# Attention pipeline: block output accumulator alternated over two PSUM banks, with query splitting and softmax denominator work moved to other steps

A Trainium2 kernel in raw Bass, reviewed for correctness before it was run.

## The reference

~~~python
import numpy as np
import jax
import jax.numpy as jnp
from jax import lax
D_MODEL = 1024
BATCH = 1
SEQ = 512
DEPTH = 2
GRID_W = 64
CTX_LEN = 256
HEAD_DIM = 64
MIX_WIDTH = D_MODEL
ATT_WIDTH = MIX_WIDTH // 2
RET_WIDTH = MIX_WIDTH // 4
FOURIER_WIDTH = MIX_WIDTH - ATT_WIDTH - RET_WIDTH
ATT_Q_HEADS = ATT_WIDTH // HEAD_DIM
ATT_KV_HEADS = ATT_Q_HEADS // 4
ATT_GROUP = ATT_Q_HEADS // ATT_KV_HEADS
KV_WIDTH = ATT_KV_HEADS * HEAD_DIM
WINDOW = 128
BLOCK = 128
RET_HEADS = RET_WIDTH // HEAD_DIM
RET_CHUNK = 128
FOURIER_GROUPS = 4
FOURIER_DIM = FOURIER_WIDTH // FOURIER_GROUPS
PROJ_SIZES = (ATT_WIDTH, KV_WIDTH, KV_WIDTH, RET_WIDTH, RET_WIDTH, RET_WIDTH, RET_WIDTH, RET_WIDTH, FOURIER_WIDTH)
PROJ_WIDTH = ATT_WIDTH + 2 * KV_WIDTH + 5 * RET_WIDTH + FOURIER_WIDTH
D_FF = 4 * D_MODEL
N_MOD = 6
ROPE_BASE = 10000.0
EPS = 1e-6
NEG_INF = -1e30
kernel_name = 'hybrid_parallel_heads_dit_block'
def rms_norm(x, g):
    xf = x.astype(jnp.float32)
    y = xf * lax.rsqrt(jnp.mean(xf * xf, axis=-1, keepdims=True) + EPS)
    return (y * g.astype(jnp.float32)).astype(x.dtype)
def modulate(x, g, shift, scale):
    return rms_norm(x, g) * (1 + scale) + shift
def rope_table(pos, dim):
    half = dim // 2
    freqs = ROPE_BASE ** (-jnp.arange(half, dtype=jnp.float32) / half)
    ang = pos.astype(jnp.float32)[:, None] * freqs[None, :]
    return jnp.cos(ang)[:, None, :], jnp.sin(ang)[:, None, :]
def rope_rotate(x, cos, sin):
    cos = cos.astype(x.dtype)
    sin = sin.astype(x.dtype)
    x1, x2 = jnp.split(x, 2, axis=-1)
    return jnp.concatenate([x1 * cos - x2 * sin, x2 * cos + x1 * sin], axis=-1)
def axial_rope(x, row_tab, col_tab):
    xr, xc = jnp.split(x, 2, axis=-1)
    return jnp.concatenate([rope_rotate(xr, *row_tab), rope_rotate(xc, *col_tab)], axis=-1)
def split_heads(t, n_heads):
    return t.reshape(t.shape[0], t.shape[1], n_heads, -1)
def split_proj(p):
    offsets = np.cumsum(PROJ_SIZES)[:-1].tolist()
    return jnp.split(p, offsets, axis=-1)
def window_attention_latent(q, k, v, k_ctx, v_ctx, sink):
    b, s, _, d = q.shape
    nb = s // BLOCK
    lc = k_ctx.shape[1]
    qb = q.reshape(b, nb, BLOCK, ATT_KV_HEADS, ATT_GROUP, d)
    def band(t):
        tp = jnp.pad(t, ((0, 0), (BLOCK, BLOCK), (0, 0), (0, 0))).reshape(b, nb + 2, BLOCK, ATT_KV_HEADS, d)
        return jnp.concatenate([tp[:, :-2], tp[:, 1:-1], tp[:, 2:]], axis=2)
    kb, vb = band(k), band(v)
    scale = d ** -0.5
    s_band = jnp.einsum('bnqhgd,bnkhd->bnhgqk', qb, kb).astype(jnp.float32) * scale
    s_ctx = jnp.einsum('bnqhgd,bkhd->bnhgqk', qb, k_ctx).astype(jnp.float32) * scale
    qi = jnp.arange(BLOCK)
    kj = jnp.arange(3 * BLOCK)
    kpos = jnp.arange(nb)[:, None] * BLOCK - BLOCK + kj[None, :]
    in_window = jnp.abs(kj[None, :] - BLOCK - qi[:, None]) <= WINDOW
    valid = in_window[None] & ((kpos >= 0) & (kpos < s))[:, None, :]
    s_band = jnp.where(valid[None, :, None, None], s_band, NEG_INF)
    s_sink = jnp.broadcast_to(
        sink.astype(jnp.float32).reshape(1, 1, ATT_KV_HEADS, ATT_GROUP, 1, 1), s_band.shape[:-1] + (1,))
    p = jax.nn.softmax(jnp.concatenate([s_band, s_ctx, s_sink], axis=-1), axis=-1)
    p_band = p[..., :3 * BLOCK].astype(v.dtype)
    p_ctx = p[..., 3 * BLOCK:3 * BLOCK + lc].astype(v.dtype)
    o = (jnp.einsum('bnhgqk,bnkhd->bnqhgd', p_band, vb)
         + jnp.einsum('bnhgqk,bkhd->bnqhgd', p_ctx, v_ctx))
    return o.reshape(b, s, ATT_Q_HEADS * d)
def context_attention(q, k, v, sink):
    b, l, _, d = q.shape
    qg = q.reshape(b, l, ATT_KV_HEADS, ATT_GROUP, d)
    s = jnp.einsum('bqhgd,bkhd->bhgqk', qg, k).astype(jnp.float32) * d ** -0.5
    s_sink = jnp.broadcast_to(
        sink.astype(jnp.float32).reshape(1, ATT_KV_HEADS, ATT_GROUP, 1, 1), s.shape[:-1] + (1,))
    p = jax.nn.softmax(jnp.concatenate([s, s_sink], axis=-1), axis=-1)
    o = jnp.einsum('bhgqk,bkhd->bqhgd', p[..., :l].astype(v.dtype), v)
    return o.reshape(b, l, ATT_Q_HEADS * d)
def retention_scan(q, k, v, log_gamma, state0):
    b, l, h, _ = q.shape
    n = l // RET_CHUNK
    idx = jnp.arange(RET_CHUNK, dtype=jnp.float32)
    diff = idx[:, None] - idx[None, :]
    inner_decay = jnp.where(diff[None] >= 0,
                            jnp.exp(jnp.maximum(diff, 0.0)[None] * log_gamma[:, None, None]), 0.0)
    xi = jnp.exp((idx[:, None] + 1.0) * log_gamma[None, :])
    zeta = jnp.exp((RET_CHUNK - 1.0 - idx)[:, None] * log_gamma[None, :])
    chunk_decay = jnp.exp(RET_CHUNK * log_gamma)
    def to_chunks(t):
        return t.reshape(b, n, RET_CHUNK, h, t.shape[-1]).swapaxes(0, 1)
    def step(state, inp):
        qc, kc, vc = inp
        sc = jnp.einsum('bihd,bjhd->bhij', qc, kc) * inner_decay[None]
        inner = jnp.einsum('bhij,bjhe->bihe', sc, vc)
        cross = jnp.einsum('bihd,bhde->bihe', qc, state) * xi[None, :, :, None]
        new_state = (state * chunk_decay[None, :, None, None]
                     + jnp.einsum('bjhd,bjhe->bhde', kc * zeta[None, :, :, None], vc))
        return new_state, inner + cross
    final, out = lax.scan(step, state0, (to_chunks(q), to_chunks(k), to_chunks(v)))
    return out.swapaxes(0, 1).reshape(b, l, h, v.shape[-1]), final
def head_group_norm(o, g):
    mu = jnp.mean(o, axis=-1, keepdims=True)
    var = jnp.mean(jnp.square(o - mu), axis=-1, keepdims=True)
    y = (o - mu) * lax.rsqrt(var + EPS)
    return y.reshape(o.shape[0], o.shape[1], -1) * g.astype(jnp.float32)
def fourier_mix(u, w):
    b, l, _ = u.shape
    uf = u.astype(jnp.float32).reshape(b, l, FOURIER_GROUPS, FOURIER_DIM)
    y = jnp.fft.fft2(uf, axes=(1, 3), norm='ortho').real
    return jnp.einsum('blgc,gcd->blgd', y, w.astype(jnp.float32)).reshape(b, l, FOURIER_WIDTH).astype(u.dtype)
def sq_relu_mlp(h, w1, w2):
    return jnp.square(jax.nn.relu(h @ w1)) @ w2
def token_mixers(a_lat, a_ctx, w_in, w_out, q_g, k_g, sink, decay_logit, gn_g, four_w,
                 row_tab, col_tab, t_tab, need_ctx):
    aq, ak, av, rq, rk, rv, rgf, rgb, fu = split_proj(a_lat @ w_in)
    cq, ck, cv, crq, crk, crv, crgf, crgb, cfu = split_proj(a_ctx @ w_in)
    q = axial_rope(rms_norm(split_heads(aq, ATT_Q_HEADS), q_g), row_tab, col_tab)
    k = axial_rope(rms_norm(split_heads(ak, ATT_KV_HEADS), k_g), row_tab, col_tab)
    v = split_heads(av, ATT_KV_HEADS)
    kc = rms_norm(split_heads(ck, ATT_KV_HEADS), k_g)
    vc = split_heads(cv, ATT_KV_HEADS)
    att_lat = window_attention_latent(q, k, v, kc, vc, sink)
    log_gamma = -jax.nn.softplus(-decay_logit.astype(jnp.float32))
    def ret_qkv(tq, tk, tv):
        return (split_heads(tq, RET_HEADS).astype(jnp.float32),
                split_heads(tk, RET_HEADS).astype(jnp.float32) * HEAD_DIM ** -0.5,
                split_heads(tv, RET_HEADS).astype(jnp.float32))
    lq, lk, lv = ret_qkv(rq, rk, rv)
    lq = rope_rotate(lq, *t_tab)
    lk = rope_rotate(lk, *t_tab)
    xq, xk, xv = ret_qkv(crq, crk, crv)
    zero = jnp.zeros((a_lat.shape[0], RET_HEADS, HEAD_DIM, HEAD_DIM), jnp.float32)
    def flip(t):
        return jnp.flip(t, axis=1)
    oc_f, st_f = retention_scan(xq, xk, xv, log_gamma[0], zero)
    oc_b, st_b = retention_scan(flip(xq), flip(xk), flip(xv), log_gamma[1], zero)
    ol_f, _ = retention_scan(lq, lk, lv, log_gamma[0], st_f)
    ol_b, _ = retention_scan(flip(lq), flip(lk), flip(lv), log_gamma[1], st_b)
    def ret_out(o_f, o_b, gf, gb):
        y = (head_group_norm(o_f, gn_g) * jax.nn.silu(gf.astype(jnp.float32))
             + head_group_norm(o_b, gn_g) * jax.nn.silu(gb.astype(jnp.float32)))
        return y.astype(gf.dtype)
    ret_lat = ret_out(ol_f, flip(ol_b), rgf, rgb)
    four_lat = fourier_mix(fu, four_w)
    m_lat = jnp.concatenate([att_lat, ret_lat, four_lat], axis=-1) @ w_out
    if not need_ctx:
        return m_lat, None
    qc = rms_norm(split_heads(cq, ATT_Q_HEADS), q_g)
    att_ctx = context_attention(qc, kc, vc, sink)
    ret_ctx = ret_out(oc_f, flip(oc_b), crgf, crgb)
    four_ctx = fourier_mix(cfu, four_w)
    m_ctx = jnp.concatenate([att_ctx, ret_ctx, four_ctx], axis=-1) @ w_out
    return m_lat, m_ctx
def setup_inputs(seed: int = 0) -> dict:
    key = jax.random.key(seed)
    ks = jax.random.split(key, 20)
    f32 = jnp.float32
    def nrm(k, shape, scale):
        return jax.random.normal(k, shape, f32) * scale
    base_logit = jnp.asarray(np.log(2.0 ** (5 + np.arange(RET_HEADS)) - 1.0), f32)
    return {
        'x': nrm(ks[0], (BATCH, SEQ, D_MODEL), 1.0),
        'c': nrm(ks[1], (BATCH, D_MODEL), 1.0),
        'ctx': nrm(ks[2], (BATCH, CTX_LEN, D_MODEL), 1.0),
        'c_ctx': nrm(ks[3], (D_MODEL,), 1.0),
        'w_mod': nrm(ks[4], (DEPTH, D_MODEL, N_MOD * D_MODEL), 0.5 * D_MODEL ** -0.5),
        'b_mod': nrm(ks[5], (DEPTH, N_MOD * D_MODEL), 0.01),
        'norm1_g': 1.0 + nrm(ks[6], (DEPTH, D_MODEL), 0.01),
        'norm2_g': 1.0 + nrm(ks[7], (DEPTH, D_MODEL), 0.01),
        'w_in': nrm(ks[8], (DEPTH, D_MODEL, PROJ_WIDTH), D_MODEL ** -0.5),
        'w_out': nrm(ks[9], (DEPTH, MIX_WIDTH, D_MODEL), MIX_WIDTH ** -0.5),
        'q_norm_g': 1.0 + nrm(ks[10], (DEPTH, HEAD_DIM), 0.01),
        'k_norm_g': 1.0 + nrm(ks[11], (DEPTH, HEAD_DIM), 0.01),
        'attn_sink': nrm(ks[12], (DEPTH, ATT_Q_HEADS), 0.5),
        'ret_decay_logit': base_logit[None, None, :] + nrm(ks[13], (DEPTH, 2, RET_HEADS), 0.1),
        'ret_gn_g': 1.0 + nrm(ks[14], (DEPTH, RET_WIDTH), 0.01),
        'fourier_w': nrm(ks[15], (DEPTH, FOURIER_GROUPS, FOURIER_DIM, FOURIER_DIM), FOURIER_DIM ** -0.5),
        'w_ff1': nrm(ks[16], (DEPTH, D_MODEL, D_FF), D_MODEL ** -0.5),
        'w_ff2': nrm(ks[17], (DEPTH, D_FF, D_MODEL), D_FF ** -0.5),
    }
def reference(x, c, ctx, c_ctx, w_mod, b_mod, norm1_g, norm2_g, w_in, w_out, q_norm_g, k_norm_g,
              attn_sink, ret_decay_logit, ret_gn_g, fourier_w, w_ff1, w_ff2):
    s = x.shape[1]
    rows = s // GRID_W
    rr, cc = jnp.meshgrid(jnp.arange(rows), jnp.arange(GRID_W), indexing='ij')
    row_tab = rope_table(rr.reshape(-1), HEAD_DIM // 2)
    col_tab = rope_table(cc.reshape(-1), HEAD_DIM // 2)
    t_tab = rope_table(jnp.arange(s), HEAD_DIM)
    silu_c = jax.nn.silu(c)
    silu_cc = jax.nn.silu(c_ctx)
    h = ctx
    for l in range(DEPTH):
        need_ctx = l < DEPTH - 1
        mod_lat = jnp.split((silu_c @ w_mod[l] + b_mod[l])[:, None, :], N_MOD, axis=-1)
        mod_ctx = jnp.split((silu_cc @ w_mod[l] + b_mod[l])[None, None, :], N_MOD, axis=-1)
        a_lat = modulate(x, norm1_g[l], mod_lat[0], mod_lat[1])
        a_ctx = modulate(h, norm1_g[l], mod_ctx[0], mod_ctx[1])
        m_lat, m_ctx = token_mixers(a_lat, a_ctx, w_in[l], w_out[l], q_norm_g[l], k_norm_g[l], attn_sink[l],
                                    ret_decay_logit[l], ret_gn_g[l], fourier_w[l],
                                    row_tab, col_tab, t_tab, need_ctx)
        x = x + mod_lat[2] * m_lat
        x = x + mod_lat[5] * sq_relu_mlp(modulate(x, norm2_g[l], mod_lat[3], mod_lat[4]), w_ff1[l], w_ff2[l])
        if need_ctx:
            h = h + mod_ctx[2] * m_ctx
            h = h + mod_ctx[5] * sq_relu_mlp(modulate(h, norm2_g[l], mod_ctx[3], mod_ctx[4]), w_ff1[l], w_ff2[l])
    return x
_drawn_inputs = setup_inputs
def setup_inputs(seed=0):
    import zlib
    import numpy as np
    out = dict(_drawn_inputs(seed))
    spreads = {}
    factors = {'norm1_g': 8.0,
     'norm2_g': 8.0,
     'q_norm_g': 8.0,
     'k_norm_g': 8.0,
     'attn_sink': 8.0,
     'ret_gn_g': 8.0}
    for name, (base, spread) in spreads.items():
        noise = np.random.default_rng([zlib.crc32(name.encode()), seed]).standard_normal(out[name].shape)
        drawn = base * np.exp(spread * noise) if base else spread * noise
        out[name] = jnp.asarray(drawn.astype(out[name].dtype))
    for name, factor in factors.items():
        out[name] = (out[name] * factor).astype(out[name].dtype)
    return out
~~~

## The kernel before

This version passed the check below.

Parts that the change does not touch are left out, as marked.

~~~python
import concourse.bass as bass
from concourse import mybir
from contextlib import ExitStack
P = 128
D, DEPTH, LAT, CTX = 1024, 2, 512, 256
KT = D // P
NT, NL = (LAT + CTX) // P, LAT // P
COLS = LAT + CTX
HD = 64
PROJ = 2304
GROUPS = [(0, 512), (512, 512), (1024, 512), (1536, 512), (2048, 256)]
DFF = 4096
CHUNK = 4
NCHUNK = DFF // P // CHUNK
UE = 1024
UP, UO, UF = 18, 8, 64
UL = UP + UO + UF
NMOD = 48
MCH = 512
NST = 5
EPS = 1e-6
WARM = 16
T_ID, T_MPREV, T_MNEXT, T_ROPE = 0, 128, 256, 384
T_TMP = T_ROPE + NL * 256
TMP_DPOS, TMP_DNEG, TMP_MPOS, TMP_MNEG, TMP_C, TMP_S, TMP_IDX, TMP_XI = 0, 128, 256, 384, 512, 640, 768, 772
TMP_W = TMP_XI + 2 * P
TABLE = T_TMP + TMP_W
# ... lines 28 to 35 left out
def build(nc, a):
    fp32, f32r, bf16 = mybir.dt.float32, mybir.dt.float32r, mybir.dt.bfloat16
    ALU, ACT, AX = mybir.AluOpType, mybir.ActivationFunctionType, mybir.AxisListType.X
    stack = ExitStack()
    def sb(name, shape, dt=fp32):
        return stack.enter_context(nc.sbuf_tensor(name, shape, dt))
    def overlay(*plans):
        got = []
        for n, plan in enumerate(plans):
            inner = ExitStack()
            target = stack if n == len(plans) - 1 else inner
            got.append([target.enter_context(nc.sbuf_tensor(*p)) for p in plan])
            inner.close()
        return got
    X = sb("X", [P, KT, COLS])
# ... lines 51 to 63 left out
    PG = [Pq, Pk, Pr, Pg, Pu]
# ... lines 65 to 84 left out
    WCS = sb("WCS", [P, 2, 2, P])
# ... lines 86 to 96 left out
    XQ = sb("XQ", [P, 2, 2, P])
    lgp = sb("lgp", [P, 2, 2])
    ZE = sb("ZE", [P, 2, 4])
    CD = sb("CD", [P, 2, 2])
# ... lines 101 to 110 left out
    def pb(name, n):
        return stack.enter_context(nc.psum_tensor(name, [P, n], fp32))
# ... lines 113 to 123 left out
    S = {n: stack.enter_context(nc.semaphore(n)) for n in names}
    raw_in = [stack.enter_context(nc.semaphore(f"raw_in{i}")) for i in range(2)]
    mod_in = [stack.enter_context(nc.semaphore(f"mod_in{i}")) for i in range(2)]
    modst_in = [stack.enter_context(nc.semaphore(f"modst_in{i}")) for i in range(NST)]
# ... lines 128 to 132 left out
    TT = [NT, NL]
    CW = [COLS, LAT]
    SPLITS = [[(0, 512), (512, 256)], [(0, 512)]]
    MOD1 = 53
    DFT_FIRST = [48, 101]
    HPOS = [0, 2, 1, 3]
    LT = UO + 32 + 64
# ... lines 140 to 142 left out
    TR_FIRST = [0, len(trs[0])]
    WALK = [[4, 5, 0, 1, 2, 3], [5, 4, 3, 2, 1, 0]]
    ITEMS = []
# ... lines 146 to 149 left out
    ITEM_FIRST = [0, 8 * TT[0]]
# ... lines 151 to 170 left out
    NST_E = 2 * (NT - 1)
    Q_TR = [TR_FIRST[l] + TT[l] + 3 for l in range(DEPTH)]
# ... lines 173 to 303 left out
    def _(pool):
# ... lines 305 to 307 left out
        def low_parts(u0, u1):
            with pool.Fori(u0 // 2, u1 // 2) as i:
                for s in range(2):
                    pool.wait_ge(S["hi_done"], i * 2 + s + 1)
                    nc.gpsimd.tensor_tensor(Wlo[:, s, :], raw[:, s, :], Whi[:, s, :], ALU.subtract).then_inc(S["lo_done"], 1)
        def norm(n, cols):
            for j in range(1, KT, 2):
                pool.wait_ge(S["a_hi"], 8 * n + j + 1)
                nc.gpsimd.tensor_tensor(Alo[:, j, 0:cols], norm_at(j)[:, 0:cols], Ahi[:, j, 0:cols], ALU.subtract).then_inc(S["a_lo_odd"], 1)
        low_parts(0, 2)
        for l in range(DEPTH):
# ... lines 319 to 322 left out
            for j in range(NT - 1):
                for d in range(2):
# ... lines 325 to 330 left out
                    nc.gpsimd.tensor_tensor(kz_at(e).rearrange("p (h d) -> p h d", h=4), Pr[:, t, 0:256].rearrange("p (h d) -> p h d", h=4),
                                            ZE[:, d, :].unsqueeze(2).to_broadcast([P, 4, HD]), ALU.mult).then_inc(S["kz_ready"], 1)
            def decayed_queries(t):
                if t >= 2:
# ... lines 335 to 349 left out
            for g in range(2):
                if g:
                    pool.wait_ge(S["kl_ready"], 2 * l + 1)
                q = slice(64 * g, 64 * g + 64)
                nc.gpsimd.tensor_tensor(kl[q, :], kT[q, :], kh[q, g, :], ALU.subtract).then_inc(S["kl_ready"], 1)
            pool.wait_ge(S["kl_ready"], 2 * l + 2)
            for t in range(TT[l]):
# ... lines 357 to 365 left out
    def _(act):
        def hi(slot, round_, sem, value):
            act.wait_ge(raw_in[slot], round_ * 16 + 16)
            if sem is not None:
                act.wait_ge(S[sem], value)
            nc.scalar.activation(Whi[:, slot, :], raw[:, slot, :], ACT.Copy).then_inc(S["hi_done"], 1)
        def hi_static(u):
            if u < DEPTH * UL:
# ... lines 374 to 420 left out
        for m in range(KT):
            act.wait_ge(S["xT_ready"], m + 1)
            nc.scalar.activation(X[:, m, :], pair[m % 2][:, 0:COLS], ACT.Copy).then_inc(S["x_ready"], 1)
            if m:
                stat_squares(0, m - 1, COLS, S["x_ready"], m)
# ... lines 426 to 428 left out
        for l in range(DEPTH):
# ... lines 430 to 432 left out
            for u in range(UP):
                last_of_group = (u % 4 == 3) if u < 16 else (u == 17)
                if last_of_group:
# ... lines 436 to 438 left out
                    for j, (gg, t, w) in enumerate(tiles):
# ... lines 440 to 447 left out
                        if g == 2:
                            nc.scalar.activation(dst[:, 0:256], src[:, 0:256], ACT.Copy, scale=HD ** -0.5).then_inc(S["p_ready"], 1)
                            nc.scalar.activation(dst[:, 256:512], src[:, 256:512], ACT.Copy).then_inc(S["p_ready"], 1)
                        else:
                            nc.scalar.activation(dst, src, ACT.Silu if g == 3 else ACT.Copy).then_inc(S["p_ready"], 1)
                hi_static(u0 + u + 2)
                if u == 0:
# ... lines 455 to 460 left out
            for j, (kind, i) in enumerate(trs[l]):
                act.wait_ge(S["tr_ready"], TR_FIRST[l] + j + 1)
                src = pair[(TR_FIRST[l] + j) % 2]
                if kind == "q":
                    dst, src = qT[:, :, i * P:(i + 1) * P], src[:, 0:512].rearrange("p (a b) -> p a b", a=4)
                elif kind == "k":
                    dst, src = kT[:, :], src[:, 0:COLS]
                else:
                    dst, src = (rqT if kind == "rq" else rkT)[:, i, 0:CW[l]], src[:, 0:CW[l]]
                nc.scalar.activation(dst, src, ACT.Copy).then_inc(S["tr_evac"], 1)
            act.wait_ge(S["mod_used"], DFT_FIRST[l] + NL)
            nc.scalar.activation(Zs[:, 0, :, :].rearrange("p a b -> p (a b)"), psA[:, :], ACT.Copy).then_inc(S["za_evac"], 1)
            if l == 0:
                act.wait_ge(S["mod_used"], DFT_FIRST[0] + NL + 1)
                nc.scalar.activation(Zc[:, :, :, :].rearrange("p a b c -> p (a b c)"), psS[:, :], ACT.Copy).then_inc(S["zc_evac"], 1)
            for g in range(2):
                for half_ in range(2):
                    nc.scalar.activation(kh[64 * half_:64 * half_ + 64, g, :], kT[64 * g:64 * g + 64, :], ACT.Copy).then_inc(S["kq_hi"], 1)
            def query_hi(b):
                if b >= 2:
                    act.wait_ge(S["s_ready"], ITEM_FIRST[l] + 8 * (b - 1))
                for g in range(2):
                    q = slice(64 * g, 64 * g + 64)
                    nc.scalar.activation(qs[q, b % 2, g, :, :], qT[q, :, b * P:(b + 1) * P], ACT.Copy).then_inc(S["qb_hi"], 1)
            query_hi(0)
            n_items = 8 * TT[l]
            act.wait_ge(S["y_ready"], 2 * l + 1)
            nc.scalar.activation(Ahi[:, 6:8, 0:LAT], psA[:, :].rearrange("p (a b) -> p a b", a=2), ACT.Copy).then_inc(S["y_hi"], 1)
            if l == 0:
                act.wait_ge(S["y_ready"], 2)
                nc.scalar.activation(Ahi[:, 6:8, LAT:COLS], psB[:, 0:512].rearrange("p (a b) -> p a b", a=2), ACT.Copy).then_inc(S["y_hi"], 1)
            def retention(s):
                if 1 <= s < TT[l] + 1:
# ... lines 494 to 496 left out
                        act.wait_ge(S["g_var"], r - 1)
                    nc.scalar.activation(sq_at(t), cent_at(t), ACT.Square).then_inc(S["g_sq"], 1)
                if 2 <= s < TT[l] + 2:
                    t, r = s - 2, l * NT + s - 2
                    act.wait_ge(S["g_var"], r + 1)
                    nc.scalar.activation(gst[:, t % 3, 2, :], gst[:, t % 3, 1, :], ACT.Sqrt).then_inc(S["g_sqrt"], 1)
                if s >= 4:
                    t, r = s - 4, l * NT + s - 4
                    act.wait_ge(S["rT_ready"], r + 1)
                    nc.scalar.activation(Ahi[:, 4:6, t * P:(t + 1) * P], (ps6, ps7)[t % 2][:, 0:256].rearrange("p (a b) -> p a b", a=2), ACT.Copy).then_inc(S["rT_hi"], 1)
            def attention(s):
                if 2 <= s < n_items + 2:
                    it = ITEM_FIRST[l] + s - 2
                    w = (len(band(ITEMS[it][1])[0]) + 2) * P
                    act.wait_ge(S["pt_ready"], it + 1)
                    if it >= 2:
                        act.wait_ge(S["pv_ready"], it - 1)
                    nc.scalar.activation(PTs[:, it % 2, 0:w], psS[:, 0:w], ACT.Copy).then_inc(S["pt_evac"], 1)
                if s < n_items:
                    it = ITEM_FIRST[l] + s
                    _, b, h, k = ITEMS[it]
                    if k == 2 and b + 1 < TT[l]:
                        query_hi(b + 1)
                    ks, _, _ = band(b)
                    w = (len(ks) + 2) * P
                    q = b % 2
                    act.wait_ge(S["s_max"], it + 1)
                    if it >= 2:
                        act.wait_ge(S["pt_ready"], it - 1)
                    nc.scalar.activation(Pb[:, it % 2, 0:w], pair[it % 2][:, 0:w], ACT.Exp, bias=nm[:, q, h:h + 1],
                                         scale=HD ** -0.5, accum_out=den[:, q, h:h + 1]).then_inc(S["s_exp"], 1)
                    if k == 7:
                        act.wait_ge(S["es_in"], l * NT + b + 1)
                        nc.scalar.activation(es[:, :], esi[:, :], ACT.Exp).then_inc(S["es_out"], 1)
                if s >= 12 and (s - 12) % 8 == 0 and (s - 12) // 8 < TT[l]:
                    b = (s - 12) // 8
                    act.wait_ge(S["aoT_ready"], l * NT + b + 1)
                    nc.scalar.activation(Ahi[:, 0:4, b * P:(b + 1) * P], ps7[:, :].rearrange("p (a b) -> p a b", a=4), ACT.Copy).then_inc(S["aoT_hi"], 1)
            for s in range(TT[l]):
                retention(s)
            for i in range(3):
                retention(TT[l] + i)
                attention(i)
            retention(TT[l] + 3)
            for s in range(3, n_items + 5):
                attention(s)
            for u in range(UO):
                hi_static(u0 + UP + u + 2)
                if u >= 1:
                    stat_squares(2 * l + 1, u - 1, CW[l], S["resid_done"], 72 * l + u)
            stat_squares(2 * l + 1, 7, CW[l], S["resid_done"], 72 * l + 8)
            norm(2 * l + 1, CW[l])
            def relu(f, hpar, p, k, before):
                act.wait_ge(S["lin_ready"], before + 1)
                nc.scalar.activation(Tb[:, k % 2, 0:CW[l]], pair[p][:, 0:CW[l]], ACT.Relu).then_inc(S["relu_done"], 1)
                act.wait_ge(S["h_full"], f + 1)
                nc.scalar.activation(Hhi[:, hpar, k, 0:CW[l]], Ab[:, k % 2, 0:CW[l]], ACT.Copy).then_inc(S["h_hi"], 1)
            lin0 = 104 * l + 8
            for k in range(4):
# ... lines 556 to 572 left out
        for t in (0, 2):
            act.wait_ge(S["out_T"], t + 1)
            nc.scalar.activation(outs[:, t, :], pair[0][:, :], ACT.Copy).then_inc(S["out_a"], 1)
    @blk.vector
    def _(dve):
        V = nc.vector
# ... lines 579 to 585 left out
        def mod_unit(w, wd, part, src, acc):
            step = 0
            for kk in range(2):
                for s in range(2):
                    new = part == 0 and kk == 0
                    if not new:
                        if kk == 0 and s == 1:
                            dve.wait_ge(S["mod_used"], w)
                        else:
                            dve.wait_ge(S["mod_step"], wd * 3 + (kk and s + 1))
                    col = csil[:, 2 * part + kk, s:s + 1]
                    if new:
# ... lines 598 to 603 left out
        def mod_reduce(l, chunk, g):
            dve.wait_ge(S["modp_ready"], g + 1)
            for s, ps in ((0, ps6), (1, ps7)):
                V.tensor_reduce(modT[:, l, bass.ds(chunk * 4, 4), s], ps[:, :].rearrange("p (t k) -> p t k", t=4),
                                axis=AX, op=ALU.add).then_inc(S["mod_red"], 1)
# ... lines 609 to 615 left out
        def norm(l, k, cols):
# ... lines 617 to 619 left out
            def low(j):
# ... lines 621 to 625 left out
                V.scalar_tensor_tensor(out=Alo[:, j, 0:LAT], in0=x[:, 0:LAT], scalar=sh[:, 0:1], in1=Ahi[:, j, 0:LAT],
                                       op0=ALU.add, op1=ALU.subtract).then_inc(S["a_lo_even"], 1)
            dve.wait_ge(S["rb_ready"], n + 1)
            for j in range(KT):
# ... lines 630 to 705 left out
        for l in range(DEPTH):
            prep_logit(l)
            norm(l, 0, COLS)
            def rotate(v, nh, C, Sn, r, out_sem):
                n, i = nh * HD, HD // (2 * r)
                v3 = v.rearrange("p (h d) -> p h d", h=nh)
                link(V.tensor_tensor(scr[:, 1, 0:n].rearrange("p (h d) -> p h d", h=nh), v3, bc(C, 1, [P, nh, HD]), ALU.mult))
                vs = v.rearrange("p (h r f i) -> p h r f i", h=nh, r=r, f=2)
                os = scr[:, 2, 0:n].rearrange("p (h r f i) -> p h r f i", h=nh, r=r, f=2)
# ... lines 715 to 726 left out
            def k_squares():
                for t in range(NT):
                    dve.wait_ge(S["p_ready"], evac_index[l, 1, t])
                    link(V.tensor_tensor(scr[:, 0, 0:P], Pk[:, t, 0:P], Pk[:, t, 0:P], ALU.mult))
                    link(V.reduce_sum(ssq[:, t, 8:10], scr[:, 0, 0:P].rearrange("p (h d) -> p h d", h=2), axis=AX))
                link(V.tensor_scalar(ssq[:, :, :], ssq[:, :, :], 1.0 / HD, EPS, ALU.mult, ALU.add), "qk_var")
            def qk_roots():
                dve.wait_ge(S["qk_sqrt"], l + 1)
                link(V.reciprocal(srt[:, :, :], srt[:, :, :]))
            def qk(t):
                for v, nh, c0, i, sem in ((Pq[:, t, :], 8, 0, 0, "q_ready"), (Pk[:, t, 0:P], 2, 8, 1, "k_ready")):
                    if i == 0 and t >= TT[l]:
                        continue
                    v3 = v.rearrange("p (h d) -> p h d", h=nh)
                    link(V.tensor_tensor(v3, v3, bc(srt[:, t, c0:c0 + nh], 2, [P, nh, HD]), ALU.mult))
                    if t < NL:
                        rotate(v, nh, ropeg[:, t, 2 * i, :], ropeg[:, t, 2 * i + 1, :], 2, sem)
                    else:
                        link(V.tensor_tensor(v3, v3, bc(qkg[:, i, :], 1, [P, nh, HD]), ALU.mult), sem)
            def rq(t):
                rotate(Pk[:, t, 256:512], 4, rope[:, t, 2, :], rope[:, t, 3, :], 1, "rq_ready")
# ... lines 748 to 753 left out
            for u in range(2, UP):
                if l == 0:
                    if u % 2 == 0 and u >= 6:
                        mod_reduce(0, u // 2 + 1, u // 2 + 1)
                    if u == 4:
# ... lines 759 to 771 left out
            dve.wait_ge(S["mod_used"], DFT_FIRST[l] + NL)
            V.tensor_copy(Zs[:, 1, :, :].rearrange("p a b -> p (a b)"), psB[:, :]).then_inc(S["zb_evac"], 1)
            dve.wait_ge(S["y_hi"], 2 * l + 1)
            V.tensor_tensor(Alo[:, 6:8, 0:LAT], psA[:, :].rearrange("p (a b) -> p a b", a=2), Ahi[:, 6:8, 0:LAT], ALU.subtract).then_inc(S["y_lo"], 1)
            if l == 0:
                dve.wait_ge(S["y_hi"], 2)
                V.tensor_tensor(Alo[:, 6:8, LAT:COLS], psB[:, 0:512].rearrange("p (a b) -> p a b", a=2), Ahi[:, 6:8, LAT:COLS], ALU.subtract).then_inc(S["y_lo"], 1)
            dve.wait_ge(S["sd_zero"], l + 1)
            for e in range(NST_E):
                j, d = e // 2, e % 2
                before = l * NST_E * 4 + 4 * (e - 1)
                if e >= 2:
                    dve.wait_ge(S["st_ready"], before)
                dve.wait_ge(S["kv_ready"], l * (NT - 1) + j + 1)
                kv = kv_at(e)
                for s in range(2):
                    for q in range(2):
                        rows_, cols_ = slice(64 * s, 64 * s + 64), slice(64 * s, 64 * s + 64)
                        V.scalar_tensor_tensor(out=SD[rows_, d, j + 1, q, cols_], in0=SD[rows_, d, j, q, cols_], scalar=CD[rows_, d, q:q + 1],
                                               in1=kv[rows_, q * P + 64 * s:q * P + 64 * s + 64], op0=ALU.mult, op1=ALU.add)\
                            .then_inc(S["st_ready"], 1)
            def query_lo(b):
                for g in range(2):
                    dve.wait_ge(S["qb_hi"], 2 * (l * NT + b) + g + 1)
                    q, across = slice(64 * g, 64 * g + 64), slice(64 - 64 * g, 128 - 64 * g)
                    V.tensor_tensor(qs[across, b % 2, g, :, :], qT[q, :, b * P:(b + 1) * P], qs[q, b % 2, g, :, :], ALU.subtract).then_inc(S["qb_lo"], 1)
            n_items = 8 * TT[l]
            def retention(s):
                if s == TT[l] - 1:
                    query_lo(0)
                if s < TT[l]:
                    t, r = s, l * NT + s
                    dve.wait_ge(S["sc_ready"], r + 1)
                    if t >= 2:
                        dve.wait_ge(S["ret_ready"], r - 1)
                    for d in range(2):
                        V.tensor_tensor(md_at(t, d).rearrange("p (s n) -> p s n", s=2), pair[t % 2][:, :].rearrange("p (s n) -> p s n", s=2)[:, :, 0:256],
                                        decay[:, d, :, :].rearrange("p (s q) n -> p s (q n)", s=2), ALU.mult).then_inc(S["md_ready"], 1)
                if 1 <= s < TT[l] + 1:
                    t, r = s - 1, l * NT + s - 1
                    g = gst[:, t % 3]
                    o3 = psS[:, (t % 2) * 512:(t % 2) * 512 + 512].rearrange("p (h d) -> p h d", h=8)
                    dve.wait_ge(S["ret_ready"], r + 1)
                    link(V.reduce_sum(g[:, 0, :], o3, axis=AX))
                    link(V.tensor_scalar(g[:, 0, :], g[:, 0, :], -1.0 / HD, None, ALU.mult))
                    V.tensor_tensor(cent_at(t).rearrange("p (h d) -> p h d", h=8), o3, bc(g[:, 0, :], 2, [P, 8, HD]), ALU.add).then_inc(S["g_cent"], 1)
                if 2 <= s < TT[l] + 2:
                    t, r = s - 2, l * NT + s - 2
                    g = gst[:, t % 3]
                    dve.wait_ge(S["g_sq"], r + 1)
                    link(V.reduce_sum(g[:, 1, :], sq_at(t).rearrange("p (h d) -> p h d", h=8), axis=AX))
                    V.tensor_scalar(g[:, 1, :], g[:, 1, :], 1.0 / HD, EPS, ALU.mult, ALU.add).then_inc(S["g_var"], 1)
                if 3 <= s < TT[l] + 3:
                    t, r = s - 3, l * NT + s - 3
                    g = gst[:, t % 3]
                    dve.wait_ge(S["g_sqrt"], r + 1)
                    link(V.reciprocal(g[:, 3, :], g[:, 2, :]))
                    dve.wait_ge(S["g_gate"], r + 1)
                    c3 = cent_at(t).rearrange("p (h d) -> p h d", h=8)
                    link(V.tensor_tensor(c3, c3, bc(g[:, 3, :], 2, [P, 8, HD]), ALU.mult))
                    if t >= 2:
                        dve.wait_ge(S["rT_ready"], r - 1)
                    V.tensor_tensor(sum_at(t), cent_at(t)[:, 0:256], cent_at(t)[:, 256:512], ALU.add).then_inc(S["ro_ready"], 1)
                if s >= 4:
                    t, r = s - 4, l * NT + s - 4
                    dve.wait_ge(S["rT_hi"], r + 1)
                    V.tensor_tensor(Alo[:, 4:6, t * P:(t + 1) * P], (ps6, ps7)[t % 2][:, 0:256].rearrange("p (a b) -> p a b", a=2),
                                    Ahi[:, 4:6, t * P:(t + 1) * P], ALU.subtract).then_inc(S["rT_lo"], 1)
            def attention(s):
                if s >= 11 and (s - 11) % 8 == 0 and (s - 11) // 8 < TT[l]:
                    b = (s - 11) // 8
                    dve.wait_ge(S["es_out"], l * NT + b + 1)
                    link(V.tensor_tensor(es[:, :], es[:, :], den[:, b % 2, :], ALU.add))
                    link(V.reciprocal(es[:, :], es[:, :]))
                    dve.wait_ge(S["pv_ready"], ITEM_FIRST[l] + 8 * b + 8)
                    V.tensor_tensor(AO[:, :].rearrange("p (h d) -> p h d", h=8), ps6[:, :].rearrange("p (h d) -> p h d", h=8),
                                    bc(es[:, :], 2, [P, 8, HD]), ALU.mult).then_inc(S["ao_ready"], 1)
                if s < n_items:
                    it = ITEM_FIRST[l] + s
                    _, b, h, k = ITEMS[it]
                    w = (len(band(b)[0]) + 2) * P
                    dve.wait_ge(S["s_ready"], it + 1)
                    link(V.reduce_max(mx[:, it % 2:it % 2 + 1], pair[it % 2][:, 0:w], axis=AX))
                    link(V.tensor_scalar(nm[:, b % 2, h:h + 1], mx[:, it % 2:it % 2 + 1], -HD ** -0.5, nsink[:, l, h:h + 1],
                                         ALU.mult, ALU.min), "s_max")
                    if k == 7:
                        if l * NT + b >= 1:
                            dve.wait_ge(S["es_out"], l * NT + b)
                        link(V.tensor_tensor(esi[:, :], nm[:, b % 2, :], sinkb[:, l, :], ALU.add), "es_in")
                    if k == 2 and b + 1 < TT[l]:
                        query_lo(b + 1)
                if s >= 12 and (s - 12) % 8 == 0 and (s - 12) // 8 < TT[l]:
                    b = (s - 12) // 8
                    dve.wait_ge(S["aoT_hi"], l * NT + b + 1)
                    V.tensor_tensor(Alo[:, 0:4, b * P:(b + 1) * P], ps7[:, :].rearrange("p (a b) -> p a b", a=4),
                                    Ahi[:, 0:4, b * P:(b + 1) * P], ALU.subtract).then_inc(S["aoT_lo"], 1)
            for s in range(TT[l]):
                retention(s)
            for i in range(3):
                retention(TT[l] + i)
                attention(i)
            retention(TT[l] + 3)
            for s in range(3, n_items + 5):
                attention(s)
            for m in range(KT):
                resid(l, 2, m, m % 2, 104 * l + m + 1)
                if m >= 2:
                    sq_add(2 * l + 1, m - 1)
            norm(l, 1, CW[l])
            w = CW[l]
            def hidden(f, hpar, k):
                dve.wait_ge(S["relu_done"], f + 1)
                V.tensor_tensor(Ab[:, k % 2, 0:w], Tb[:, k % 2, 0:w], Tb[:, k % 2, 0:w], ALU.mult).then_inc(S["h_full"], 1)
                dve.wait_ge(S["h_hi"], f + 1)
                V.tensor_tensor(Hlo[:, hpar, k, 0:w], Ab[:, k % 2, 0:w], Hhi[:, hpar, k, 0:w], ALU.subtract).then_inc(S["h_lo"], 1)
            lin0 = 104 * l + 8
            for k in range(4):
# ... lines 889 to 919 left out
            for m in range(KT):
                resid(l, 5, m, m % 2, lin0 + 88 + m + 1)
                if l == 0 and m >= 2:
                    sq_add(2, m - 1)
            if l == 0:
# ... lines 925 to 931 left out
    def _(pe):
        mm = nc.tensor.matmul
        def tr(out, in_, n=P):
            return nc.tensor.transpose(out, in_, ident[0:n, 0:n])
        def mod_sums(w, wd, acc):
            pe.wait_ge(S["mod_used"], w + 1)
            pe.wait_ge(S["mod_step"], wd * 3 + 3)
            for s, ps in ((0, ps6), (1, ps7)):
                for t in range(4):
                    last = tr(ps[:, t * P:(t + 1) * P], acc[:, s, t * P:(t + 1) * P])
            last.then_inc(S["modp_ready"], 1)
        def token_sums(n, squares, tiles_, first, last_):
            for t in range(tiles_):
                ins = mm(psS[:, t:t + 1], squares[:, t * P:(t + 1) * P], ones[:, :], start=(first and t == 0), stop=(last_ and t == tiles_ - 1))
            return ins
        def first_stats(m):
# ... lines 948 to 968 left out
        pe.wait_ge(S["consts_in"], 10 * 16)
        tr(ps7[:, 0:96], rows[0:96, 0, :], 96).then_inc(S["rows_T"], 1)
        tr(ps7[:, 96:144], rows[0:48, 1, :], 48).then_inc(S["rows_T"], 1)
        pe.wait_ge(S["par_ready"], 2)
        maccs = [macc[:, :, :], Tb[:, :, 0:MCH]]
# ... lines 974 to 990 left out
        for l in range(DEPTH):
# ... lines 992 to 1092 left out
            if l == 0:
                pe.wait_ge(S["zc_evac"], 1)
                for c in range(2):
                    for s in range(2):
                        last = mm(psB[:, c * 256:(c + 1) * 256], WCS[:, s, c, :], Zc[:, s, c, :], start=(s == 0), stop=(s == 1))
                last.then_inc(S["y_ready"], 1)
            key_values(4, NST_E)
            pe.wait_ge(S["y_lo"], 2 * l + (2 if l == 0 else 1))
            n_items = 8 * TT[l]
            def retention(s):
                if s < TT[l]:
                    t, r = s, l * NT + s
                    tc = slice(t * P, (t + 1) * P)
                    if t >= 2:
                        pe.wait_ge(S["md_ready"], 2 * (r - 1))
                    for h in range(4):
                        q = slice(64 * (h % 2), 64 * (h % 2) + 64)
                        c0 = 512 * (h % 2) + P * (h // 2)
                        last = mm(pair[t % 2][:, c0:c0 + P], rkT[q, h // 2, tc], rqT[q, h // 2, tc], start=True, stop=True)
                    last.then_inc(S["sc_ready"], 1)
                    if t == 0:
# ... lines 1114 to 1117 left out
                    for d in range(2):
                        for q in range(2):
                            c0 = (t % 2) * 512 + d * 256 + q * P
                            mm(psS[:, c0:c0 + P], xq_at(t)[:, (2 * d + q) * P:(2 * d + q + 1) * P], SD[:, d, WALK[d].index(t), q, :], start=(d == 0 and q == 0), stop=False)
                if 1 <= s < TT[l] + 1:
                    t, r = s - 1, l * NT + s - 1
                    pe.wait_ge(S["md_ready"], 2 * r + 2)
                    for d in range(2):
                        for h in range(4):
                            c0 = (t % 2) * 512 + d * 256 + h * HD
                            last = mm(psS[:, c0:c0 + HD], md_at(t, d)[:, HPOS[h] * P:(HPOS[h] + 1) * P], Pr[:, t, 256 + h * HD:256 + (h + 1) * HD],
                                      start=False, stop=(d == 1 and h == 3))
                    last.then_inc(S["ret_ready"], 1)
                if s >= 4:
# ... lines 1132 to 1135 left out
                    for q in range(2):
                        last = tr((ps6, ps7)[t % 2][:, q * P:(q + 1) * P], sum_at(t)[:, q * P:(q + 1) * P])
                    last.then_inc(S["rT_ready"], 1)
            def attention(s):
# ... lines 1140 to 1144 left out
                if s < n_items:
                    it = ITEM_FIRST[l] + s
                    _, b, h, k = ITEMS[it]
                    ks, mprev, mnext = band(b)
                    nb = len(ks)
                    g = h // 4
                    q = qs[:, b % 2, g, h % 4, :]
                    hi_rows = slice(64 * g, 64 * g + 64)
                    if k == 0:
                        pe.wait_ge(S["qb_lo"], 2 * (l * NT + b) + 2)
                    dst = pair[it % 2]
                    if s >= 2:
                        pe.wait_ge(S["s_exp"], it - 1)
                    pieces = [(0, LAT, 2 * P)]
                    if nb:
# ... lines 1160 to 1162 left out
                    for c0, k0, n in pieces:
                        mm(dst[:, c0:c0 + n], q, kh[:, g, k0:k0 + n], start=True, stop=False)
                        for i, mt in ((0, mprev), (1, mnext)):
                            if mt is not None and c0 <= (2 + mt) * P < c0 + n:
                                mm(dst[:, (2 + mt) * P:(3 + mt) * P], identb[:, :], maskb[:, i, :], start=False, stop=False)
                        last = mm(dst[:, c0:c0 + n], q[hi_rows], kl[hi_rows, k0:k0 + n], start=False, stop=True)
                    last.then_inc(S["s_ready"], 1)
                if 2 <= s < n_items + 2:
                    it = ITEM_FIRST[l] + s - 2
                    nk = len(band(ITEMS[it][1])[0]) + 2
                    pe.wait_ge(S["s_exp"], it + 1)
                    if s >= 3:
                        pe.wait_ge(S["pt_evac"], it)
                    for i in range(nk):
                        last = tr(psS[:, i * P:(i + 1) * P], Pb[:, it % 2, i * P:(i + 1) * P])
                    last.then_inc(S["pt_ready"], 1)
                if 3 <= s < n_items + 3:
                    it = ITEM_FIRST[l] + s - 3
                    _, b, h, k = ITEMS[it]
                    keys = [NL, NL + 1] + band(b)[0]
                    pe.wait_ge(S["pt_evac"], it + 1)
                    if k == 0 and b > 0:
                        pe.wait_ge(S["ao_ready"], l * NT + b)
                    for i, kt in enumerate(keys):
                        last = mm(ps6[:, h * HD:(h + 1) * HD], PTs[:, it % 2, i * P:(i + 1) * P],
                                  Pk[:, kt, P + (h // 4) * HD:P + (h // 4 + 1) * HD], start=(i == 0), stop=(i == len(keys) - 1))
                    last.then_inc(S["pv_ready"], 1)
                if s >= 12 and (s - 12) % 8 == 0 and (s - 12) // 8 < TT[l]:
                    b = (s - 12) // 8
                    pe.wait_ge(S["ao_ready"], l * NT + b + 1)
                    if b >= 1:
                        pe.wait_ge(S["aoT_lo"], l * NT + b)
                    for q in range(4):
                        last = tr(ps7[:, q * P:(q + 1) * P], AO[:, q * P:(q + 1) * P])
                    last.then_inc(S["aoT_ready"], 1)
            for s in range(TT[l]):
                retention(s)
            for i in range(3):
                retention(TT[l] + i)
                attention(i)
            retention(TT[l] + 3)
            pe.wait_ge(S["rT_lo"], l * NT + TT[l])
            keep_clock(WARM)
            for s in range(3, n_items + 5):
                attention(s)
            pe.wait_ge(S["aoT_lo"], l * NT + TT[l])
            def tile(dst, slot, offs, hi_, lo_, opens=True, closes=True):
                for i, off in enumerate(offs):
                    wh, wl = Whi[:, slot, off:off + P], Wlo[:, slot, off:off + P]
                    first, fin = opens and i == 0, closes and i == len(offs) - 1
                    for wt, x, f, e in ((wh, hi_, first, False), (wh, lo_, False, False), (wl, hi_, False, fin)):
                        for c0, cn in SPLITS[l]:
                            last = mm(dst[:, c0:c0 + cn], wt, x[:, i, c0:c0 + cn], start=f, stop=e)
                return last
            k8 = [k * P for k in range(KT)]
            for u in range(UO):
                uu = u0 + UP + u
                pe.wait_ge(S["lo_done"], uu + 1)
                if u >= 2:
                    pe.wait_ge(S["resid_done"], 72 * l + u - 1)
                tile(pair[u % 2], uu % 2, k8, Ahi, Alo).then_inc(S["lin_ready"], 1)
            stats(2 * l + 1, TT[l])
            spread(2 * l + 1, TT[l])
            pe.wait_ge(S["lo_done"], uf + 2)
            for k in range(KT):
                pe.wait_ge(*a_lo(2 * l + 1, k))
                for i in range(2):
                    last = tile(pair[i], (uf + i) % 2, k8[k:k + 1], Ahi[:, k:k + 1], Alo[:, k:k + 1], k == 0, k == KT - 1)
                    if k == KT - 1:
                        last.then_inc(S["lin_ready"], 1)
            for k in (2, 3):
                uu = uf + k
                pe.wait_ge(S["lo_done"], uu + 1)
                pe.wait_ge(S["relu_done"], 32 * l + k - 1)
                tile(pair[k % 2], uu % 2, k8, Ahi, Alo).then_inc(S["lin_ready"], 1)
            def ff2(c, par, k, uu, slot):
                pe.wait_ge(S["lo_done"], uu + 1)
# ... lines 1240 to 1251 left out
            def half(c, par, mod):
                for k in range(8):
                    uu = uf + 4 + c * 8 + k
                    slot = (uf + k) % 2
                    if k < 4:
# ... lines 1257 to 1259 left out
                        if k < 2:
                            pe.wait_ge(S["resid_done"], 72 * l + 7 + c * 8 + k)
                        tile(pair[k % 2], slot, k8, Ahi, Alo).then_inc(S["lin_ready"], 1)
                    else:
                        ff2(c, par, k - 4, uu, slot)
                    if mod and k in (4, 7):
                        pe.wait_ge(S["mod_evac"], c * 2 + 12 + (k == 7))
                        j = 3 if k == 4 else 7
# ... lines 1268 to 1334 left out
_INS = ["x", "c", "ctx", "c_ctx", "w_mod", "b_mod", "norm1_g", "norm2_g", "w_in", "w_out", "q_norm_g", "k_norm_g",
        "attn_sink", "ret_decay_logit", "ret_gn_g", "fourier_w", "w_ff1", "w_ff2"]
def kernel(**inputs):
# ... lines 1338 to 1344 left out
    for name in _INS + list(consts):
        v = _np.ascontiguousarray(consts[name] if name in consts else inputs[name])
        arrays[f"in_{name}_dram"] = v
        args[name] = nc.dram_tensor(f"in_{name}_dram", v.shape, _mybir.dt.from_np(v.dtype), kind="ExternalInput").ap()
    args["out"] = nc.dram_tensor("out_0_dram", (1, LAT, D), _mybir.dt.float32, kind="ExternalOutput").ap()
# ... lines 1350 to 1353 left out
~~~

## The change

The change removes stalls at block boundaries of the attention loop. Each query block accumulates its PV product in `ps6` or `ps7` by block parity, and the transposed output goes back into the same bank. TensorE can then start the next block in the other bank without waiting for the normalised output. The high and low parts of the next block's queries are made at steps 5 and 6 instead of step 2, and the denominator's reciprocal is taken one step before it is used.

~~~diff
--- before.py
+++ after.py
@@ -514,9 +514,9 @@
                     nc.scalar.activation(PTs[:, it % 2, 0:w], psS[:, 0:w], ACT.Copy).then_inc(S["pt_evac"], 1)
                 if s < n_items:
                     it = ITEM_FIRST[l] + s
                     _, b, h, k = ITEMS[it]
-                    if k == 2 and b + 1 < TT[l]:
+                    if k == 5 and b + 1 < TT[l]:
                         query_hi(b + 1)
                     ks, _, _ = band(b)
                     w = (len(ks) + 2) * P
                     q = b % 2
@@ -530,9 +530,9 @@
                         nc.scalar.activation(es[:, :], esi[:, :], ACT.Exp).then_inc(S["es_out"], 1)
                 if s >= 12 and (s - 12) % 8 == 0 and (s - 12) // 8 < TT[l]:
                     b = (s - 12) // 8
                     act.wait_ge(S["aoT_ready"], l * NT + b + 1)
-                    nc.scalar.activation(Ahi[:, 0:4, b * P:(b + 1) * P], ps7[:, :].rearrange("p (a b) -> p a b", a=4), ACT.Copy).then_inc(S["aoT_hi"], 1)
+                    nc.scalar.activation(Ahi[:, 0:4, b * P:(b + 1) * P], (ps6, ps7)[b % 2][:, :].rearrange("p (a b) -> p a b", a=4), ACT.Copy).then_inc(S["aoT_hi"], 1)
             for s in range(TT[l]):
                 retention(s)
             for i in range(3):
                 retention(TT[l] + i)
@@ -789,17 +789,17 @@
                         rows_, cols_ = slice(64 * s, 64 * s + 64), slice(64 * s, 64 * s + 64)
                         V.scalar_tensor_tensor(out=SD[rows_, d, j + 1, q, cols_], in0=SD[rows_, d, j, q, cols_], scalar=CD[rows_, d, q:q + 1],
                                                in1=kv[rows_, q * P + 64 * s:q * P + 64 * s + 64], op0=ALU.mult, op1=ALU.add)\
                             .then_inc(S["st_ready"], 1)
-            def query_lo(b):
-                for g in range(2):
-                    dve.wait_ge(S["qb_hi"], 2 * (l * NT + b) + g + 1)
-                    q, across = slice(64 * g, 64 * g + 64), slice(64 - 64 * g, 128 - 64 * g)
-                    V.tensor_tensor(qs[across, b % 2, g, :, :], qT[q, :, b * P:(b + 1) * P], qs[q, b % 2, g, :, :], ALU.subtract).then_inc(S["qb_lo"], 1)
+            def query_lo(b, g):
+                dve.wait_ge(S["qb_hi"], 2 * (l * NT + b) + g + 1)
+                q, across = slice(64 * g, 64 * g + 64), slice(64 - 64 * g, 128 - 64 * g)
+                V.tensor_tensor(qs[across, b % 2, g, :, :], qT[q, :, b * P:(b + 1) * P], qs[q, b % 2, g, :, :], ALU.subtract).then_inc(S["qb_lo"], 1)
             n_items = 8 * TT[l]
             def retention(s):
                 if s == TT[l] - 1:
-                    query_lo(0)
+                    query_lo(0, 0)
+                    query_lo(0, 1)
                 if s < TT[l]:
                     t, r = s, l * NT + s
                     dve.wait_ge(S["sc_ready"], r + 1)
                     if t >= 2:
@@ -837,15 +837,17 @@
                     dve.wait_ge(S["rT_hi"], r + 1)
                     V.tensor_tensor(Alo[:, 4:6, t * P:(t + 1) * P], (ps6, ps7)[t % 2][:, 0:256].rearrange("p (a b) -> p a b", a=2),
                                     Ahi[:, 4:6, t * P:(t + 1) * P], ALU.subtract).then_inc(S["rT_lo"], 1)
             def attention(s):
-                if s >= 11 and (s - 11) % 8 == 0 and (s - 11) // 8 < TT[l]:
-                    b = (s - 11) // 8
+                if s >= 10 and (s - 10) % 8 == 0 and (s - 10) // 8 < TT[l]:
+                    b = (s - 10) // 8
                     dve.wait_ge(S["es_out"], l * NT + b + 1)
                     link(V.tensor_tensor(es[:, :], es[:, :], den[:, b % 2, :], ALU.add))
                     link(V.reciprocal(es[:, :], es[:, :]))
+                if s >= 11 and (s - 11) % 8 == 0 and (s - 11) // 8 < TT[l]:
+                    b = (s - 11) // 8
                     dve.wait_ge(S["pv_ready"], ITEM_FIRST[l] + 8 * b + 8)
-                    V.tensor_tensor(AO[:, :].rearrange("p (h d) -> p h d", h=8), ps6[:, :].rearrange("p (h d) -> p h d", h=8),
+                    V.tensor_tensor(AO[:, :].rearrange("p (h d) -> p h d", h=8), (ps6, ps7)[b % 2][:, :].rearrange("p (h d) -> p h d", h=8),
                                     bc(es[:, :], 2, [P, 8, HD]), ALU.mult).then_inc(S["ao_ready"], 1)
                 if s < n_items:
                     it = ITEM_FIRST[l] + s
                     _, b, h, k = ITEMS[it]
@@ -857,14 +859,14 @@
                     if k == 7:
                         if l * NT + b >= 1:
                             dve.wait_ge(S["es_out"], l * NT + b)
                         link(V.tensor_tensor(esi[:, :], nm[:, b % 2, :], sinkb[:, l, :], ALU.add), "es_in")
-                    if k == 2 and b + 1 < TT[l]:
-                        query_lo(b + 1)
+                    if k in (5, 6) and b + 1 < TT[l]:
+                        query_lo(b + 1, k - 5)
                 if s >= 12 and (s - 12) % 8 == 0 and (s - 12) // 8 < TT[l]:
                     b = (s - 12) // 8
                     dve.wait_ge(S["aoT_hi"], l * NT + b + 1)
-                    V.tensor_tensor(Alo[:, 0:4, b * P:(b + 1) * P], ps7[:, :].rearrange("p (a b) -> p a b", a=4),
+                    V.tensor_tensor(Alo[:, 0:4, b * P:(b + 1) * P], (ps6, ps7)[b % 2][:, :].rearrange("p (a b) -> p a b", a=4),
                                     Ahi[:, 0:4, b * P:(b + 1) * P], ALU.subtract).then_inc(S["aoT_lo"], 1)
             for s in range(TT[l]):
                 retention(s)
             for i in range(3):
@@ -1180,21 +1182,19 @@
                     it = ITEM_FIRST[l] + s - 3
                     _, b, h, k = ITEMS[it]
                     keys = [NL, NL + 1] + band(b)[0]
                     pe.wait_ge(S["pt_evac"], it + 1)
-                    if k == 0 and b > 0:
-                        pe.wait_ge(S["ao_ready"], l * NT + b)
+                    if k == 0 and b > 1:
+                        pe.wait_ge(S["aoT_lo"], l * NT + b - 1)
                     for i, kt in enumerate(keys):
-                        last = mm(ps6[:, h * HD:(h + 1) * HD], PTs[:, it % 2, i * P:(i + 1) * P],
+                        last = mm((ps6, ps7)[b % 2][:, h * HD:(h + 1) * HD], PTs[:, it % 2, i * P:(i + 1) * P],
                                   Pk[:, kt, P + (h // 4) * HD:P + (h // 4 + 1) * HD], start=(i == 0), stop=(i == len(keys) - 1))
                     last.then_inc(S["pv_ready"], 1)
                 if s >= 12 and (s - 12) % 8 == 0 and (s - 12) // 8 < TT[l]:
                     b = (s - 12) // 8
                     pe.wait_ge(S["ao_ready"], l * NT + b + 1)
-                    if b >= 1:
-                        pe.wait_ge(S["aoT_lo"], l * NT + b)
                     for q in range(4):
-                        last = tr(ps7[:, q * P:(q + 1) * P], AO[:, q * P:(q + 1) * P])
+                        last = tr((ps6, ps7)[b % 2][:, q * P:(q + 1) * P], AO[:, q * P:(q + 1) * P])
                     last.then_inc(S["aoT_ready"], 1)
             for s in range(TT[l]):
                 retention(s)
             for i in range(3):
~~~

## The check

The check is the build for the chip, then a run in the instruction-level simulator with its race detector on. The run must end, and the outputs must be finite and agree with the reference within bounds. The ways it can end:

A. it passes
B. a data race: two accesses to the same memory (SBUF, PSUM or DRAM) that nothing orders, a PSUM bank conflict among them
C. a semaphore race: a wait that different increments can meet, or an increment or clear that is not ordered with a wait and can change what the wait sees
D. deadlock or hang: instructions wait on each other for ever, whether the build finds the cycle, the simulator stops, or the run times out
E. NaN or inf turns up in an output or on the way
F. wrong values: finite, but they differ from the reference by more than the check allows
G. a read of memory that was never written or still holds another tile's data, or an access out of bounds
H. the build refuses the kernel: no space, an operand or instruction that the hardware rules do not allow, or a check of the builder such as low-precision accumulation
I. the chip stops the program with an error

## The review, before the run

Steps are numbered `s`. Block b owns items 8b to 8b+7. Its PV products are issued at s = 8b+3 to 8b+10, and its AO multiply falls at s = 8b+11. Its transposes and their evacuation fall at s = 8b+12.

**Banks `ps6`/`ps7`, the greatest risk.** Bank b%2 passes through five stages.
- TensorE writes PV. VectorE reads it after `pv_ready >= ITEM_FIRST[l] + 8 * b + 8`.
- TensorE transposes AO into the same bank after `ao_ready >= l * NT + b + 1`, so VectorE's read has ended.
- ScalarE reads after `aoT_ready`. VectorE reads after `aoT_hi` and increments `aoT_lo`.
- Block b+2 reopens the bank at k == 0 with `pe.wait_ge(S["aoT_lo"], l * NT + b - 1)`. With b = 2 in layer 0 that is 1, which is block 0 evacuated. With b = 2 in layer 1 it is 7, and layer 0 contributed exactly 6.

The removed waits are not missed. The old `ao_ready` wait at k == 0 protected a single bank, and block b+1 now writes the other one. The old `aoT_lo` wait before the transposes is covered by the wait at the start of that block's PV. Blocks 0 and 1 have no wait of their own, but `pe.wait_ge(S["rT_lo"], l * NT + TT[l])` precedes `attention(3)`. It closes every retention read of both banks, and the first PV is at s = 3.

At s = 8b+12 TensorE also issues PV for item 8b+9, in the opposite bank. ScalarE and VectorE therefore read a bank that TensorE is not writing. Each head's group opens and closes before the next, as it did in `ps6` alone. After the loop, `aoT_lo >= l*NT + TT[l]` covers both banks.

**AO, single buffer.** It is written at 8b+11 and read by the transposes at 8b+12. VectorE waits `aoT_hi` at 8b+12, before the next write at 8b+19. Safe.

**`es`, `den`, `esi`.** ScalarE writes `es` at 8b+7. VectorE updates it at 8b+10 after `es_out >= l*NT+b+1`, which comes after all eight exps of the block. The multiply reads it at 8b+11. The next ScalarE write, at 8b+15, needs the `es_in` that VectorE raises at 8b+15, after the multiply. Nothing between 8b+10 and 8b+11 writes `es`. `den[:, b % 2]` is next written at item 8b+16, after that item's `s_max`. The last update is at s = n_items+2, and the loop reaches n_items+4.

**`qs` slots.** `query_hi(b+1)` at k == 5 still waits `s_ready >= ITEM_FIRST[l] + 8 * b` once b+1 >= 2, so TensorE has finished block b-1, the last user of that slot. `query_lo(b+1, k-5)` waits `qb_hi` at 2(l·NT+b+1)+1 at k = 5 and +2 at k = 6. It still makes two increments per block in the order g = 0, 1. TensorE's k == 0 wait, `2 * (l * NT + b) + 2`, is met by the increment at step 8b+6 of the block before. Block 0 gets both calls in `retention(TT[l]-1)`.

**Deadlock.**
- VectorE at 8b+5 needs ScalarE's `query_hi`, which ScalarE issues before its own `s_max` wait of that step.
- VectorE at 8b+10 needs `es_out` from ScalarE's step 8b+7.
- VectorE at 8b+11 needs PV from TensorE's step 8b+10.
- TensorE at 8b+19 needs VectorE's step 8b+12.

Every wait points to an earlier step, or to an earlier place in the same one. There is no cycle.

**Semaphores.** `aoT_lo`, `qb_lo` and `ao_ready` are each raised in one engine's program order. The counts per block do not change.

**Shapes and numerics.** Both banks are sliced as 512 fp32 columns, one 2 KiB bank each. The arithmetic is unchanged. The Trainium skill's PSUM page requires ordering by bank, and the parity scheme keeps to that.

**Least trust.** The omitted TensorE code deserves it: the body of `keep_clock` and the opening lines of `attention`. Scratch matmuls into `ps7` inside the loop would now spoil odd blocks. The visible `keep_clock(WARM)` comes after the `rT_lo` wait and before any PV, on the same engine, so it is harmless. Those opening lines most plausibly hold the startup waits, such as `kl_ready`, that the visible part lacks. `link`, also omitted, must complete the reciprocal before the multiply, but the old code relied on it in the same way.

Chances: A 90, B 4, C 1, D 2, E 0.5, F 1.5, G 0.5, H 0.5, I 0.
Forecast: A

## The result

The version passed the check.

## Which parts matter

Each of these was run through the same check:

- the change without its part at lines 518 to 518 (from `if k == 2 and b + 1 < TT[l]:`) of the kernel before: passed the check
- the change without its part at lines 1184 to 1196 (from `if k == 0 and b > 0:`) of the kernel before: failed with a data race ("PsumBankConflict: PSUM bank conflict (core 0): Activation READ(ps6) and the earlier PE WRITE(ps6) both use PSUM bank 6, partitions 0-31, and nothing orders them: the earlier instruction is PE instruction #1343 and engine Activation is only synchronized with PE instructions through #1327. Two engines may not access one 2048-byte PSUM bank within the same 32-partition quadrant at the same time, reads included and whether or not their bytes overlap (here partitions 0-127 on PE and 0-127 on Activation): the bank is one single-ported RAM per partition and the")

## Why

The change holds because the bank choice moved at every site together, and because each hand-over of a bank still carries a semaphore.

**The bank is chosen by the same rule everywhere.** TensorE's PV products and transposes, VectorE's AO multiply, ScalarE's high part and VectorE's low part all use `(ps6, ps7)[b % 2]`. The products of block b are issued at steps 8b+3 to 8b+10. The multiply follows at 8b+11, and the transposes and both evacuations at 8b+12. From 8b+11 to 8b+18 TensorE's products belong to block b+1 and go to the other bank.

The run without the TensorE part decides how much this matters. There, PV stays in `ps6` and the transposes in `ps7`, while ScalarE reads `ps6` for an even block.

At s = 12 TensorE issues item 9's products, then the transposes that raise `aoT_ready`. ScalarE's wait on `aoT_ready` covers TensorE's instructions up to those transposes and none after. Item 10's products at s = 13 write `ps6` with nothing ordering them against ScalarE's read. The tool reported that kind of pair: "engine Activation is only synchronized with PE instructions through #1327", with the write at #1343. That #1343 belongs to s = 13 was not counted out.

**PV result before transposes.** Both now share a bank, so `pe.wait_ge(S["ao_ready"], l * NT + b + 1)` now guards the bank as well as the read of `AO`. TensorE's other visible waits at step 8b+12 do not reach VectorE's multiply of step 8b+11. For block 0, `s_exp` at 11 leads back only to VectorE's step 10. Dropping this wait would let the transposes overwrite sums still being read (not run).

**Evacuation before reuse.** Each block b above 1 waits `pe.wait_ge(S["aoT_lo"], l * NT + b - 1)` at its first product. The value is 1 for block 2 of layer 0 and 7 for block 2 of layer 1, so the block two before has been evacuated. Blocks 0 and 1 rely on `pe.wait_ge(S["rT_lo"], l * NT + TT[l])`, which precedes `attention(3)`, where the first product is issued.

This order also has a second support. In layer 0, item 16's products wait for `pt_evac` at 17. ScalarE reaches that only after `s_max` at 17, which VectorE raises at step 16, after its low part of step 12 in program order. So the new `aoT_lo` wait may be redundant; whether the check passes without it was not run.

**Queries.** The run that puts ScalarE's test back to `k == 2` passed. Making the high part earlier is harmless, because `query_hi` waits `S["s_ready"], ITEM_FIRST[l] + 8 * (b - 1)` before reusing a slot, and each `query_lo(b, g)` waits its own `qb_hi` count. That edit is therefore one of timing. The count stays two `qb_lo` per block, as TensorE's wait `2 * (l * NT + b) + 2` requires. Losing the g = 1 call would leave that wait unmet (not run).

**Denominator.** VectorE adds `den` and takes the reciprocal at 8b+10, after `es_out` for block b. ScalarE's next write of `es`, at 8b+15, needs an `es_in` that VectorE raises after the multiply of 8b+11.

The evidence does not separate the lines of the TensorE part. It has no run without the `es` move, the `query_lo` split or the ScalarE and VectorE bank edits, and no timing.

## On a chip

A chip run would still have to show that no two engines meet in one bank: by the Trainium skill's PSUM page the hardware does not arbitrate, and a collision raises an error and can damage data. The simulator pass supports the order in the code, but no chip run and no measure of the intended speed-up is shown.

## The review in hindsight

The forecast of A was right. The deciding step was following one bank through product, multiply, transpose, evacuation and reuse with step numbers, and noting that at 8b+12 the next block's products go to the "opposite bank". The run without the TensorE part shows that this is one place where the change could break. The count of `aoT_lo` at 1 and 7 closed the reuse.

One point was left shallow. The review presents the `aoT_lo` wait as what holds block b+2 back, and does not notice that the chain from `pt_evac` through `s_exp` and `s_max` already leads back to the evacuation. This did not affect the verdict. The review also closed the `query_hi` move by its waits, and the run with that line put back shows the move is not needed for correctness.

## What to carry to other kernels

When one PSUM accumulator becomes two chosen by parity, list every engine's access to either bank and check that all use the same index; a run here with one engine left on the old scheme was a bank conflict. Where results and their transposes share a bank, check a wait for each hand-over: sums read before transposes are written, and both evacuations done before the bank opens again. When a step moves earlier or later on one engine, trace again each order it relied on, through the semaphore waits and through the program order of the engine that raises each increment.
